# A change to a kernel

A Trainium2 kernel in raw Bass. Each change is traced through the code before it is run; then its result is given, and at the end why.

## The inputs

From the reference program:

~~~python
D_MODEL = 1024
BATCH = 1
SEQ = 512
DEPTH = 1
CHUNK = 64
Q_BLOCK = 128
HEAD_DIM = 64
N_HEADS_SPARSE = 8
N_HEADS_SB = 8
W_SPARSE = N_HEADS_SPARSE * HEAD_DIM
W_SB = N_HEADS_SB * HEAD_DIM
N_IDX_HEADS = 8
IDX_DIM = 64
INDEX_TOPK = 256
N_BUCKETS = 32
MAX_DISTANCE = 128
D_FF = -(-8 * D_MODEL // (3 * 256)) * 256
RMS_EPS = 1e-6
IN_SIZES = (W_SPARSE, W_SPARSE, W_SPARSE,
            N_IDX_HEADS * IDX_DIM, IDX_DIM, N_IDX_HEADS,
            W_SB, W_SB, W_SB,
            D_MODEL, D_MODEL)
IN_WIDTH = sum(IN_SIZES)
kernel_name = 'hybrid_dsa_stickbreaking_block'
_drawn_inputs = setup_inputs
def setup_inputs(seed: int = 0) -> dict:
    key = jax.random.key(seed)
    ks = jax.random.split(key, 16)
    f32 = jnp.float32
    def w(k, shape, fan_in):
        return jax.random.normal(k, shape, f32) * fan_in ** -0.5
    def gain(k):
        return 1.0 + 0.05 * jax.random.normal(k, (DEPTH, D_MODEL), f32)
    return {
        'x': jax.random.normal(ks[0], (BATCH, SEQ, D_MODEL), f32),
        'w_in': w(ks[1], (DEPTH, D_MODEL, IN_WIDTH), D_MODEL),
        'w_branch_sparse': w(ks[2], (DEPTH, W_SPARSE, D_MODEL), W_SPARSE),
        'w_branch_sb': w(ks[3], (DEPTH, W_SB, D_MODEL), W_SB),
        'w_out': w(ks[4], (DEPTH, D_MODEL, D_MODEL), D_MODEL),
        'w_gate_up': w(ks[5], (DEPTH, D_MODEL, 2 * D_FF), D_MODEL),
        'w_down': w(ks[6], (DEPTH, D_FF, D_MODEL), D_FF),
        'g_pre_mix': gain(ks[7]),
        'g_post_mix': gain(ks[8]),
        'g_pre_ffn': gain(ks[9]),
        'g_post_ffn': gain(ks[10]),
        'rel_bias': 0.5 * jax.random.normal(ks[11], (N_BUCKETS, N_HEADS_SPARSE), f32),
    }
def setup_inputs(seed=0):
    import zlib
    import numpy as np
    out = dict(_drawn_inputs(seed))
    spreads = {}
    factors = {}
    for name, (base, spread) in spreads.items():
        noise = np.random.default_rng([zlib.crc32(name.encode()), seed]).standard_normal(out[name].shape)
        drawn = base * np.exp(spread * noise) if base else spread * noise
        out[name] = __import__('jax').numpy.asarray(drawn.astype(out[name].dtype))
    for name, factor in factors.items():
        out[name] = (out[name] * factor).astype(out[name].dtype)
    return out
~~~

## The kernel

This version passes the check below. Parts that the changes do not touch are left out, as marked.

~~~python
import math
from contextlib import ExitStack
import numpy as np
import concourse.bass as bass
from concourse import mybir
F32 = mybir.dt.float32
F32R = mybir.dt.float32r
ACT = mybir.ActivationFunctionType
ALU = mybir.AluOpType
P = 128
D, S = 1024, 512
KC = D // P
TB = S // P
HD = 64
HEADS = 8
# ... lines 16 to 18 left out
FF = -(-8 * D // (3 * 256)) * 256
FC = FF // P
EPS = 1e-6
BUCKETS, MAX_DISTANCE = 32, 128
W = HEADS * HD
# ... lines 24 to 29 left out
KW = HD + HEADS
WARM = 14
RING = 4
T_QKB = 0
T_V = T_QKB + 2
# ... lines 35 to 41 left out
T_DOWN = T_UP + 2 * FC
T_END = T_DOWN + FC
PACK = {4: 0, 3: 512, 1: 896, 2: 1024}
TRI = 1280
ALL = 2 * HEADS
FILL = T_BR - T_FILL
GATES = T_GA - T_FILL
READ = PAIRS + 2
LAST = 4
REPLACED = -3.4e38
OUTSIDE = -3.0e38
MASKED = -1.0e30
FIRST_FILL = 16
STEPS = (5, 8, 1)
ROUNDS = TOPK // 8
FIRST_ROUNDS = 11
def fill_range(i, part):
    first = FIRST_FILL + i * sum(STEPS) + sum(STEPS[:part])
# ... lines 60 to 62 left out
def t5_bucket(rel):
    half = BUCKETS // 2
# ... lines 65 to 70 left out
def bias_runs():
    runs = []
    for e in range(383):
        b = t5_bucket(e - 255)
        if runs and runs[-1][0] == b:
            runs[-1][2] = e + 1
        else:
            runs.append([b, e, e + 1])
    runs[-1][2] = 384
    return runs
def build(nc, first, gain_cols, first_kw, x, w_in, w_branch_sparse, w_branch_sb, w_out, w_gate_up, w_down,
          g_pre_mix, g_post_mix, g_pre_ffn, g_post_ffn, rel_bias, out):
    ctx = ExitStack()
    def sem(name):
        return ctx.enter_context(nc.semaphore(name))
    top = [0]
    def sb(name, cols, dt=F32, rows=P):
        shape = [rows] + (list(cols) if isinstance(cols, (list, tuple)) else [cols])
        t = nc.alloc_sbuf_tensor_at(name, shape, dt, offset=base + top[0])
        top[0] += -(-int(np.prod(shape[1:])) * 4 // 32) * 32
        return t
    base = -(-nc.sbuf_base // 512) * 512
    h_hi, h_lo = sb("h_hi", [KC, S], F32R), sb("h_lo", [KC, S], F32R)
    raw = sb("raw", [4, 1024])
# ... lines 95 to 104 stand in the diff
    rel_t = sb("rel_t", BUCKETS, rows=HEADS)
    rel_far = sb("rel_far", 1, rows=HEADS)
    g_cols = sb("g_cols", KC)
    top[0] = zone1 = -(-top[0] // 512) * 512
    proj = sb("proj", [16, S])
    v_tok = sb("v_tok", [TB, 1024])
    heads_out = top[0]
    o_hi, o_lo = sb("o_hi", [KC, S], F32R), sb("o_lo", [KC, S], F32R)
    score = sb("score", TRI)
    zone2 = top[0]
    e_buf = sb("e_buf", [2, TRI])
# ... lines 116 to 123 left out
    end = top[0]
    top[0] = zone2
    x_in = sb("x_in", [TB, D])
    qi_twice, qi_lo = sb("qi_twice", [HEADS, S], F32R), sb("qi_lo", [HEADS, S], F32R)
    ki_at = top[0]
    ki_both, ki_hi = sb("ki_both", S, F32R), sb("ki_hi", S, F32R)
    kw_raw = sb("kw_raw", [KC, KW])
    assert top[0] <= end
    top[0] = zone2
    wi_t = sb("wi_t", S)
    f_bias, zeros8 = sb("f_bias", 384, rows=HEADS), sb("zeros8", 384, rows=HEADS)
    top[0] = ki_at
    x_square = sb("x_square", D)
    top[0] = w_hi_at + 4 * D
    one_row = sb("one_row", P, rows=1)
    top[0] = w_hi_at + 4 * 3 * D
    g_in = sb("g_in", D, rows=1)
    top[0] = zone2 - 4 * TRI
    kw_hi, kw_lo = sb("kw_hi", [KC, KW], F32R), sb("kw_lo", [KC, KW], F32R)
    assert top[0] <= zone2
    top[0] = zone1
    xg_hi = sb("xg_hi", [KC, S], F32R)
    after_xg = top[0]
    xf = sb("xf", [RING, 1024])
    xg_lo = sb("xg_lo", [KC, S], F32R)
    top[0] = after_xg
    wv_hi, wv_lo = sb("wv_hi", [LAST, 1024], F32R), sb("wv_lo", [LAST, 1024], F32R)
    top[0] = heads_out
# ... lines 152 to 158 stand in the diff
    ends = sb("ends", TRI)
    top[0] = zone1
    wo_hi, wo_lo = sb("wo_hi", [LAST, D], F32R), sb("wo_lo", [LAST, D], F32R)
    wu_hi, wu_lo = sb("wu_hi", [2, D], F32R), sb("wu_lo", [2, D], F32R)
    top[0] = zone1
    wd_hi, wd_lo = sb("wd_hi", [LAST, D], F32R), sb("wd_lo", [LAST, D], F32R)
    top[0] = zone1
    act = sb("act", [FC, S])
    d_hi, d_lo = sb("d_hi", [2, S], F32R), sb("d_lo", [2, S], F32R)
    silu = sb("silu", [2, S])
    y_buf = sb("y_buf", [TB, D])
    g_mix_row, g_out_row, g_ffn_row = sb("g_mix_row", D), sb("g_out_row", D), sb("g_ffn_row", D)
    assert top[0] <= zone2
    top[0] = zone2
    m_hi, m_lo = sb("m_hi", [KC, S], F32R), sb("m_lo", [KC, S], F32R)
    x1 = sb("x1", [TB, D])
    end = max(end, top[0])
    ps = ctx.enter_context(nc.psum_tensor("ps", [P, 8, 512], F32))
    flat = ps[:, :, :].rearrange("p b n -> p (b n)")
    def bank(b, cols=512):
        return ps[:, b, 0:cols]
# ... lines 180 to 184 left out
    def z(s, a, b):
        return flat[:, Z[s] + a:Z[s] + b]
    f_dram = nc.dram_tensor("f_dram", (HEADS, 384), F32, kind="Internal").ap()
    f_copies = nc.dram_tensor("f_copies", (HEADS, P, 384), F32, kind="Internal").ap()
    def sems(*names):
        return [sem(n) for n in names]
    x_in_got, x1_in = sems(*(f"x_in_got{t}" for t in range(TB))), sems(*(f"x1_in{t}" for t in range(TB)))
    small_in, kw_in, g_cols_in, g_row_in = sems("small_in", "kw_in", "g_cols_in", "g_row_in")
    first_in = sems(*(f"first_in{c}" for c in range(KC)))
    xg_hi_done, xg_lo_done, wq_hi0_done, wq_hi_done, wq_lo_done = sems(
        "xg_hi_done", "xg_lo_done", "wq_hi0_done", "wq_hi_done", "wq_lo_done")
    chunk_done, qi_rest_done = sems("chunk_done", "qi_rest_done")
# ... lines 197 to 212 stand in the diff
    qk_hi_done, q_lo_done, k_lo_done = sems("qk_hi_done", "q_lo_done", "k_lo_done")
    v_hi_done, v_lo_done, scores_done = sems("v_hi_done", "v_lo_done", "scores_done")
    out_done, o_hi_done, o_lo_done = sems("out_done", "o_hi_done", "o_lo_done")
    att_rest_done, att_out_done = sems("att_rest_done", "att_out_done")
    ends_done, keep_done, beta_done, scan_done = sems("ends_done", "keep_done", "beta_done", "scan_done")
    a_hi_done, a_lo_done = sems("a_hi_done", "a_lo_done")
    bias_mask_done, logits_done, neg_max_done, exp_done = sems("bias_mask_done", "logits_done", "neg_max_done", "exp_done")
    p_inv_done, probs_done, probs_turned = sems("p_inv_done", "probs_done", "probs_turned")
    sigmoid_done, gated, mixed, summed = sems("sigmoid_done", "gated", "mixed", "summed")
    m_hi_done, m_lo_done = sems("m_hi_done", "m_lo_done")
    silu_done, act_done, d_hi_done, d_lo_done = sems("silu_done", "act_done", "d_hi_done", "d_lo_done")
# ... lines 224 to 233 left out
    def _(sp):
# ... lines 235 to 251 left out
        def pair(d, j, src, first=None):
# ... lines 253 to 258 left out
            for u in range(2):
                dst, s = src(raw[:, at((d % 2) * 2 + u), :], j, u)
                sp.dma_start(dst, s).then_inc(raw_in, 16)
        def cols(w, first, step_j, step_u):
# ... lines 263 to 317 left out
        sp.wait_ge(m_lo_done, KC)
        sp.dma_start(g_mix_row[:, :], g_post_mix[0:1, :].partition_broadcast(P)).then_inc(g_mix_in, 16)
        sp.dma_start(x1[:, 0, :], x_rows[:, 0, :]).then_inc(x1_in[0], 16)
        sp.dma_start(g_ffn_row[:, :], g_pre_ffn[0:1, :].partition_broadcast(P)).then_inc(g_ffn_in, 16)
        sp.dma_start(x1[:, 1, :], x_rows[:, 1, :]).then_inc(x1_in[1], 16)
        pair(T_UP // 2, 0, cols(wup, 0, P, FF))
        for t in (2, 3):
            sp.dma_start(x1[:, t, :], x_rows[:, t, :]).then_inc(x1_in[t], 16)
        pair(T_UP // 2 + 1, 1, cols(wup, 0, P, FF))
        sp.dma_start(g_out_row[:, :], g_post_ffn[0:1, :].partition_broadcast(P)).then_inc(g_out_in, 16)
        with sp.Fori(2, FC) as j:
            pair(j + T_UP // 2, j, cols(wup, 0, P, FF))
        loop(T_DOWN, FC // 2, rows(w_down[0]))
        for t in range(TB - 1):
# ... lines 332 to 338 stand in the diff
    @block.tensor
    def _(pe):
        mm = nc.tensor.matmul
        def weights(t):
            pe.wait_ge(w_hi_done, t + 1)
            pe.wait_ge(w_lo_done, t + 1)
        def chunk_mms(acc, slot, c, first, last, a_hi_, a_lo_, hi=w_hi, lo=w_lo):
# ... lines 346 to 350 left out
        def proj_part(acc, slot, c0, c1, hi=w_hi, lo=w_lo):
# ... lines 352 to 354 left out
        def proj_blocks(i, t0, t1):
            hi, lo = (w_hi, w_lo) if i < 2 else (wu_hi, wu_lo)
# ... lines 357 to 360 left out
        def token_block(t, slot, act_hi_, act_lo_, first, last, hi=w_hi, lo=w_lo):
# ... lines 362 to 366 left out
        def token_tile(slot, act_hi_, act_lo_, first, last, order=range(TB), before=None, signal=None,
                       hi=w_hi, lo=w_lo):
            for i, t in enumerate(order):
                if before:
                    before(i)
                ins = token_block(t, slot, act_hi_, act_lo_, first, last, hi, lo)
# ... lines 373 to 381 stand in the diff
                if before:
                    before(t, i)
                ins = token_block(t, i, *acts[i], False, i == LAST - 1, hi, lo)
                if t == TB - 1:
                    ins.then_inc(tile_done, 1)
                elif i == LAST - 1:
# ... lines 388 to 393 stand in the diff
            ins.then_inc(block_turned, 1)
        def first_part(k, tile, u, t0, t1):
            if t0 == 0:
                weights(tile + u)
            pe.wait_ge(h_lo_done, k * TB + t1)
            ins = proj_blocks(u, t0, t1)
            if t1 == TB:
                ins.then_inc(tile_done, 1)
# ... lines 402 to 409 left out
        pe.wait_ge(const, 2)
# ... lines 411 to 444 left out
        def indexer_scores(h):
# ... lines 446 to 448 left out
            if h == 0:
                pe.wait_ge(qi_rest_done, 1)
                pe.wait_ge(ki_halves_done, 3)
# ... lines 452 to 454 left out
            for b in (3, 2, 1):
                n, rows = (b + 1) * P, slice(b * P, (b + 1) * P)
                dst = z(s, PACK[b + 1], PACK[b + 1] + n)
# ... lines 458 to 460 left out
        def heads_b_steps(first, end):
            for s in range(first, end):
                u, c = s // KC, s % KC
                if c == 0:
                    weights(T_QKB + u)
                    pe.wait_ge(qi_rest_done, u + 1)
                ins = proj_part(bank(u), u, c, c + 1)
# ... lines 468 to 474 stand in the diff
                     ident[HD:KW, HD:KW], start=True, stop=True)
        ins.then_inc(wi_done, 1)
        steps = (4, 8, 11, 14, 16)
        for j in range(PAIRS):
            heads_b_steps(steps[j], steps[j + 1])
            indexer_scores(2 * j)
            indexer_scores(2 * j + 1)
        def v_banks(i):
            if i == 0:
                pe.wait_ge(acc_free, PAIRS + 2)
            else:
                pe.wait_ge(idx_relu, min(HEADS, HEADS - 2 + i))
        for c in range(KC):
            weights(T_V + c)
            hi, lo, slot = value_slot(c)
            ins = token_tile(slot, h_hi[:, c, :], h_lo[:, c, :], c == 0, c == KC - 1,
                             order=(0, 3, 1, 2) if c == 0 else range(TB),
                             before=v_banks if c == 0 else None,
                             signal=v_done if c == KC - 1 else None, hi=hi, lo=lo)
            ins.then_inc(tile_done, 1)
        def fill(first, end):
            for s in range(first, end):
                k, c = s // KC, s % KC
                if c == 0:
# ... lines 499 to 501 left out
                    else:
                        pe.wait_ge(acc_free, READ + k - 1)
                hi, lo, slot = fill_slot(k)
                ins = proj_part(bank(k % 2), slot, c, c + 1, hi, lo)
                if c == KC - 1:
                    ins.then_inc(tile_done, 1)
        def scores(i):
# ... lines 509 to 515 left out
            elif i <= HEADS:
                pe.wait_ge(beta_done, i)
            else:
                pe.wait_ge(logits_done, i - HEADS)
            for b in (3, 2, 0, 1):
                n, a = (b + 1) * P, PACK[b + 1]
# ... lines 522 to 532 stand in the diff
            if i:
                pe.wait_ge(att_out_done, i)
            else:
                pe.wait_ge(va_kept, TB)
                pe.wait_ge(vb_kept, TB)
# ... lines 538 to 585 left out
        for c in range(KC // 2):
            pe.wait_ge(m_lo_done, c + 1)
            weights(T_OUT + c)
            token_tile(c % 2, m_hi[:, c, :], m_lo[:, c, :], c == 0, False,
                       order=(0, 2, 1, 3) if c == 0 else range(TB),
                       before=out_banks if c == 0 else None).then_inc(tile_done, 1)
# ... lines 592 to 602 left out
        def up(j):
            for u in range(2):
                for g in range(2):
# ... lines 606 to 608 left out
                    proj_part(bank(2 * u + g), g, 0, KC).then_inc(tile_done, 1)
        with pe.Fori(1, FC // 2) as j:
            up(j)
        def activations(c):
            pe.wait_ge(d_hi_done, c + 1)
            pe.wait_ge(d_lo_done, c + 1)
        def down(c, u, first, order=range(TB), before=None):
            weights(c + T_DOWN)
            activations(c)
            token_tile(u, d_hi[:, u, :], d_lo[:, u, :], first, False, order=order, before=before).then_inc(tile_done, 1)
        def down_banks(i):
            if i == 0:
                pe.wait_ge(act_done, 1 + FC)
            if i == TB - 1:
                pe.wait_ge(act_done, 2 + FC)
        down(0, 0, True, order=(0, 2, 3, 1), before=down_banks)
        down(1, 1, False)
        with pe.Fori(1, (FC - LAST) // 2) as j:
# ... lines 627 to 633 stand in the diff
        def split(d, u):
            sc.wait_ge(raw_in, d * 32 + 32)
            if not isinstance(d, int) or d >= 1:
                sc.wait_ge(tile_done, d * 2 + (u - 1))
            run(w_hi[:, at(u), :], raw[:, at((d % 2) * 2 + u), :], ACT.Copy).then_inc(w_hi_done, 1)
        def read_out(t, u, slot, scale):
            sc.wait_ge(tile_done, t + 1)
            run(proj[:, at(slot), :], ps[:, at(u), :], ACT.Copy, scale=scale).then_inc(acc_free, 1)
        def split_qk(i):
            g, h = i // 2, i % 2
            r = slice(HD * h, HD * h + HD)
            sc.wait_ge(acc_free, 2 * g + (PAIRS + 2))
            if i >= 2:
                sc.wait_ge(scores_done, i - 1)
            run(q_twice[r, h, :], proj[r, 2 * g, :], ACT.Copy).then_inc(qk_hi_done, 1)
            run(k_both[r, h, :], proj[r, 2 * g + 1, :], ACT.Copy).then_inc(qk_hi_done, 1)
            o = slice(HD - HD * h, P - HD * h)
            run(q_twice[o, h, :], proj[r, 2 * g, :], ACT.Copy).then_inc(qk_hi_done, 1)
        def split_v(g):
# ... lines 653 to 656 left out
            first = (g * P + W) % (2 * W)
            run(v_both[:, :, :, 0:HD], v_tok[:, :, first:first + P].rearrange("p t (h d) -> p h t d", h=2),
                ACT.Copy).then_inc(v_hi_done, 1)
        def square(k, t, src, dst):
            run(dst, src, ACT.Square, accum_out=sumsq[:, k * TB + t:k * TB + t + 1]).then_inc(squared[k], 1)
        def root(k, t):
            i = slice(k * TB + t, k * TB + t + 1)
            sc.wait_ge(var_done[k], t + 1)
            run(std[:, i], var[:, i], ACT.Sqrt).then_inc(root_done[k], 1)
# ... lines 666 to 694 left out
        run(kw_hi[:, :, :], kw_raw[:, :, :], ACT.Copy).then_inc(kw_hi_done, 1)
        split(T_QKB // 2, 0)
        split(T_QKB // 2, 1)
        def split_value(c):
            hi, _, slot = value_slot(c)
            sc.wait_ge(raw_in, (T_V + c) // 2 * 32 + 32)
            if c >= LAST:
                sc.wait_ge(tile_done, T_V + c - LAST + 1 - 2 if c < LAST + 2 else T_V + c - 1)
            run(hi[:, slot, :], raw[:, (T_V + c) % 4, :], ACT.Copy).then_inc(w_hi_done, 1)
        sc.wait_ge(xg_lo_done, KC)
        sc.wait_ge(wq_lo_done, KC)
        split_value(0)
        split_value(1)
# ... lines 708 to 715 stand in the diff
                run(qi_twice[r, 2 * t + h, :], ps[r, t, :], ACT.Copy).then_inc(qi_hi_done, 1)
                run(qi_twice[o, 2 * t + h, :], ps[r, t, :], ACT.Copy).then_inc(qi_hi_done, 1)
        split_value(2)
        split_value(3)
        def keep_sb(j, u, first):
            read_out(first + u, u, j * 2 + u, HD ** -0.5 if u == 0 else 1.0)
        for h in range(HEADS):
# ... lines 723 to 727 left out
            run(relu_buf[:, s, PACK[2]:TRI], z(1 - s, PACK[2], TRI), ACT.Relu, scale=HD ** -0.5).then_inc(idx_relu, 1)
# ... lines 729 to 743 left out
        def split_fill(k):
            hi, _, slot = fill_slot(k)
            sc.wait_ge(raw_in, (T_FILL + k) // 2 * 32 + 32)
            sc.wait_ge(tile_done, T_FILL + k - 2)
            run(hi[:, slot, :], raw[:, (T_FILL + k) % 4, :], ACT.Copy).then_inc(w_hi_done, 1)
        def tile_end(k):
            sc.wait_ge(tile_done, T_FILL + k + 1)
# ... lines 751 to 757 left out
            run(proj[:, slot, :], bank(k % 2), ACT.Copy,
                scale=HD ** -0.5 if k < GATES and k % 2 == 0 else 1.0).then_inc(acc_free, 1)
            if k + 3 < FILL + 2:
                split_fill(k + 3)
        def tiles(first, end):
            for k in tiles_ended(first, end):
                tile_end(k)
        def keep_and_break(i):
# ... lines 766 to 775 stand in the diff
            for b in (3, 2, 0, 1):
                e = e_buf[:, h, PACK[b + 1]:PACK[b + 1] + (b + 1) * P]
                ins = run(e, e, ACT.Exp, bias=neg_max[:, h, b:b + 1], accum_out=p_sum[:, h, b:b + 1])
            ins.then_inc(exp_done, 1)
        def turned_hi(i):
            sc.wait_ge(probs_turned, i + 1)
            run(a_hi[:, :], z(1, 0, TRI), ACT.Copy).then_inc(a_hi_done, 1)
        def att_rest_of(i):
# ... lines 784 to 786 left out
            run(att_rest[:, :], ps[HD:P, 5, :], ACT.Copy).then_inc(att_rest_done, 1)
        def out_hi(i):
            r, chunk = slice(HD * (i % 2), HD * (i % 2) + HD), (i // 2 + PAIRS) % KC
            sc.wait_ge(att_out_done, i + 1)
            run(o_hi[r, chunk, :], att_out[r, :], ACT.Copy).then_inc(o_hi_done, 1)
        def gate(slot):
            sc.wait_ge(acc_free, READ + GATES + slot + 1)
            run(proj[:, slot, :], proj[:, slot, :], ACT.Sigmoid).then_inc(sigmoid_done, 1)
# ... lines 795 to 828 left out
        split(T_OUT // 2, 1)
        split(T_OUT // 2 + 1, 0)
        split(T_OUT // 2 + 1, 1)
        for c in range(KC // 2, KC):
# ... lines 833 to 847 stand in the diff
        def first_norm(t):
            square_out(t)
            root(1, t)
        def second_norm(t):
            square_x1(t)
            root(2, t)
        first_norm(0)
        for u in range(2):
            sc.wait_ge(raw_in, T_UP // 2 * 32 + 32)
            sc.wait_ge(tile_done, T_OUT + KC // 2 - 1 + u)
            run(w_hi[:, u, :], raw[:, (T_UP + u) % 4, :], ACT.Copy).then_inc(w_hi_done, 1)
# ... lines 859 to 861 left out
        for u in range(2):
            run(wu_hi[:, u, :], raw[:, (T_UP + 2 + u) % 4, :], ACT.Copy).then_inc(w_hi_done, 1)
# ... lines 864 to 883 left out
        for u in range(2):
            sc.wait_ge(tile_done, T_UP + u + 1)
            run(w_hi[:, u, :], raw[:, (T_UP + u) % 4, :], ACT.Copy).then_inc(w_hi_done, 1)
            if u == 0:
                run(silu[:, 0, :], bank(0), ACT.Silu).then_inc(silu_done, 1)
        sc.wait_ge(tile_done, T_UP + 3)
        run(silu[:, 1, :], bank(2), ACT.Silu).then_inc(silu_done, 1)
# ... lines 891 to 899 left out
        sc.wait_ge(d_lo_done, 2 * LAST)
        for i in range(LAST):
            c = FC - LAST + i
            sc.wait_ge(raw_in, (T_DOWN + c) // 2 * 32 + 32)
# ... lines 904 to 912 stand in the diff
        nc.gpsimd.memset(one_row[:, :], 1.0).then_inc(const, 1)
        nc.gpsimd.memset(ident[:, :], 0.0).then_inc(const_gp, 1)
        gp.wait_ge(const_gp, 1)
        nc.gpsimd.affine_select(ident[:, :], ident[:, :], pattern=[[-1, P]], base=0, channel_multiplier=1,
                                compare_op=ALU.not_equal, fill=1.0).then_inc(const, 1)
        def split(d, u):
            gp.wait_ge(w_hi_done, d * 2 + (u + 1))
            nc.gpsimd.tensor_tensor(w_lo[:, at(u), :], raw[:, at((d % 2) * 2 + u), :], w_hi[:, at(u), :], sub).then_inc(w_lo_done, 1)
        def split_qk(i, tiles):
            g, h = i // 2, i % 2
            r = slice(HD * h, HD * h + HD)
            gp.wait_ge(w_lo_done, tiles)
            gp.wait_ge(q_lo_done, i + 2)
            gp.wait_ge(qk_hi_done, 3 * i + 1)
            nc.gpsimd.tensor_tensor(q_lo[r, h, :], proj[r, 2 * g, :], q_twice[r, h, :], sub).then_inc(q_lo_done, 1)
            gp.wait_ge(q_lo_done, i + 3)
        def split_v(g):
            gp.wait_ge(v_hi_done, g + 1)
            first = (g * P + W) % (2 * W)
            nc.gpsimd.tensor_tensor(v_both[:, :, :, HD:P], v_tok[:, :, first:first + P].rearrange("p t (h d) -> p h t d", h=2),
                                    v_both[:, :, :, 0:HD], sub).then_inc(v_lo_done, 1)
# ... lines 934 to 954 left out
        for c in range(KC):
            rest_wq(c)
            if c == KC - 1:
                gp.wait_ge(h_hi_done, TB)
                gp.wait_ge(wq_lo_done, KC)
                nc.gpsimd.memset(zeros8[:, :], 0.0).then_inc(const_gp, 1)
                gp.wait_ge(const_gp, 2)
            if c == 3:
                gp.wait_ge(wq_lo_done, c + 1)
                for h in range(2):
                    if h:
                        gp.wait_ge(qi_lo_zeroed, h)
                    nc.gpsimd.memset(qi_lo[HD - HD * h:P - HD * h, h::2, :].bitcast(F32), 0.0).then_inc(qi_lo_zeroed, 1)
                gp.wait_ge(qi_lo_zeroed, 2)
        split(T_QKB // 2, 0)
        split(T_QKB // 2, 1)
        def split_value(c):
# ... lines 972 to 1005 stand in the diff
        split_v(0)
        def split_fill(k):
            hi, lo, slot = fill_slot(k)
            gp.wait_ge(w_hi_done, T_FILL + k + 1)
            nc.gpsimd.tensor_tensor(lo[:, slot, :], raw[:, (T_FILL + k) % 4, :], hi[:, slot, :], sub).then_inc(w_lo_done, 1)
        def tiles(first, end):
            for k in tiles_ended(first, end):
# ... lines 1013 to 1019 left out
        for i in range(ALL):
            first, end = fill_range(i, 0)
# ... lines 1022 to 1042 left out
        for c in range(KC // 2, KC):
            gp.wait_ge(w_hi_done, T_OUT + c + 1)
            nc.gpsimd.tensor_tensor(wo_lo[:, c - KC // 2, :], raw[:, (T_OUT + c) % 4, :], wo_hi[:, c - KC // 2, :],
                                    sub).then_inc(w_lo_done, 1)
        split(T_UP // 2, 0)
        split(T_UP // 2, 1)
        for u in range(2):
            gp.wait_ge(w_hi_done, T_UP + u + 3)
            nc.gpsimd.tensor_tensor(wu_lo[:, u, :], raw[:, (T_UP + 2 + u) % 4, :], wu_hi[:, u, :], sub).then_inc(w_lo_done, 1)
        with gp.Fori(T_UP // 2 + 2, (T_END - LAST) // 2) as d:
            for u in range(2):
                split(d, u)
        gp.wait_ge(d_lo_done, 4 * LAST)
        for i in range(LAST):
# ... lines 1057 to 1065 stand in the diff
        sub = ALU.subtract
        def variance(k, t):
            i = slice(k * TB + t, k * TB + t + 1)
            ve.wait_ge(squared[k], t + 1)
            ts(var[:, i], sumsq[:, i], 1.0 / D, EPS, ALU.mult, ALU.add).then_inc(var_done[k], 1)
        def inverse(k, t):
            i = slice(k * TB + t, k * TB + t + 1)
            ve.wait_ge(root_done[k], t + 1)
            nc.vector.reciprocal(rstd[:, i], std[:, i]).then_inc(inverse_done[k], 1)
            ve.wait_ge(inverse_done[k], t + 1)
        def scale_rows(k, t, dst, src, gain):
            inverse(k, t)
            stt(dst, src, rstd[:, k * TB + t:k * TB + t + 1], gain, ALU.mult, ALU.mult).then_inc(x_normed, 1)
        def rest_turned(k, t):
            ve.wait_ge(h_hi_done, k * TB + t + 1)
            b = 2 * t if k else 4
            tt(h_lo[:, :, t * P:(t + 1) * P], flat[:, b * 512:(b + 2) * 512].rearrange("p (c n) -> p c n", n=P),
               h_hi[:, :, t * P:(t + 1) * P], sub).then_inc(h_lo_done, 1)
        ve.sem_inc(act_done, 2)
        def rest_x(c):
            ve.wait_ge(xg_hi_done, c + 1)
            stt(xg_lo[:, c, :], xf[:, c % RING, 0:S], g_cols[:, c:c + 1], xg_hi[:, c, :], ALU.mult, sub).then_inc(xg_lo_done, 1)
# ... lines 1088 to 1102 left out
                rest_turned(0, c - TB)
        ve.wait_ge(kw_hi_done, 1)
        tt(kw_lo[:, :, :], kw_raw[:, :, :], kw_hi[:, :, :], sub).then_inc(kw_lo_done, 1)
        ve.wait_ge(small_turned, 1)
        far = t5_bucket(-MAX_DISTANCE - 1)
# ... lines 1108 to 1124 stand in the diff
                    ins = ts(w_tok[:, b, :], ps[:, 7, b * HEADS:(b + 1) * HEADS], rstd[:, b:b + 1], None, ALU.mult)
                ins.then_inc(w_tok_done, 1)
            ve.wait_ge(qi_hi_done, 4 * t + 4)
            ve.wait_ge(qi_lo_zeroed, 2)
            for h in range(2):
# ... lines 1130 to 1139 stand in the diff
            for b in (3, 2, 1):
                a, n = PACK[b + 1], (b + 1) * P
                src, w = relu_buf[:, h % 2, a:a + n], w_tok[:, b, h:h + 1]
                if h == 0:
                    ins = ts(score[:, a:a + n], src, w, None, ALU.mult)
# ... lines 1145 to 1149 left out
        def k_rest(i):
# ... lines 1151 to 1153 left out
            tt(k_both[o, h, :], proj[r, 2 * g + 1, :], k_both[r, h, :], sub).then_inc(k_lo_done, 1)
# ... lines 1155 to 1193 left out
        def logits_and_max(i):
# ... lines 1195 to 1206 left out
            ts(neg_max[:, h, :], row_max[:, h, :], -1.0, None, ALU.mult).then_inc(neg_max_done, 1)
# ... lines 1208 to 1216 left out
        def turned_lo(i):
            ve.wait_ge(a_hi_done, i + 1)
            tt(a_lo[:, :], z(1, 0, TRI), a_hi[:, :], sub).then_inc(a_lo_done, 1)
        def sum_out(i):
            r = slice(HD * (i % 2), HD * (i % 2) + HD)
            ve.wait_ge(att_rest_done, i + 1)
            if 2 <= i:
                ve.wait_ge(o_lo_done, i - 1)
            tt(att_out[r, :], ps[0:HD, 5, :], att_rest[:, :], ALU.add).then_inc(att_out_done, 1)
        def rest_out(i):
            r, chunk = slice(HD * (i % 2), HD * (i % 2) + HD), (i // 2 + PAIRS) % KC
# ... lines 1228 to 1233 stand in the diff
        best_eight(FIRST_ROUNDS)
        k_rest(2)
        for i in range(ALL):
            if i + 1 < HEADS:
# ... lines 1238 to 1256 left out
        for c in range(KC):
            u = c % 2
            ve.wait_ge(sigmoid_done, 2 * c + 2 if c else 3)
            ve.wait_ge(tile_done, T_BR + c + 1)
            tt(proj[:, c, :], proj[:, c, :], bank(4 * u + 2), ALU.mult).then_inc(gated, 1)
            tt(proj[:, KC + c, :], proj[:, KC + c, :], bank(4 * u + 3), ALU.mult).then_inc(mixed, 1)
            ve.wait_ge(gated, c + 1)
            ve.wait_ge(mixed, c + 1)
            tt(proj[:, c, :], proj[:, c, :], proj[:, KC + c, :], ALU.add).then_inc(summed, 1)
            ve.wait_ge(summed, c + 1)
# ... lines 1267 to 1291 stand in the diff
        for t in range(2):
            out_sum(t)
            sum_x1(t)
            second_norm(t)
# ... lines 1296 to 1305 left out
        def up(j):
            for u in range(2):
                ve.wait_ge(silu_done, j * 2 + (u + 1))
                ve.wait_ge(tile_done, j * 4 + (T_UP + 2 * u + 2))
                tt(act[:, at(j * 2 + u), :], silu[:, at(u), :], ps[:, 2 * u + 1:2 * u + 2, :], ALU.mult).then_inc(act_done, 1)
        def rest_act(j):
            for u in range(2):
                ve.wait_ge(d_hi_done, j * 2 + (u + 1))
                tt(d_lo[:, at(u), :], act[:, at(j * 2 + u), :], d_hi[:, at(u), :], sub).then_inc(d_lo_done, 1)
# ... lines 1315 to 1317 left out
        up(FC // 2 - 1)
        with ve.Fori(1, (FC - LAST) // 2) as j:
            rest_act(j)
        for i in range(LAST):
            c = FC - LAST + i
            ve.wait_ge(d_hi_done, c + 1)
            tt(h_lo[:, i, :], act[:, c, :], h_hi[:, i, :], sub).then_inc(d_lo_done, 1)
# ... lines 1325 to 1341 stand in the diff
def kernel(**inputs):
    import concourse.bacc as bacc
    from concourse.bass_utils import run_bass_kernel_spmd
    nc = bacc.Bacc("TRN2", target_bir_lowering=False, num_devices=1)
    arrays, args = {}, []
    w = np.asarray(inputs["w_in"][0])
    laid = {"first": np.concatenate([np.asarray(inputs["x"][0]).T, w[:, COL_QI:COL_QI + W]], axis=1).reshape(KC, P, 2 * S),
# ... lines 1349 to 1360 left out
~~~

## The check

Each version is built for the chip and then run in the instruction-level simulator with its race detector on. The run must end, and the outputs must be finite and agree with the reference within bounds. A version can fail by a data race, a semaphore race, a deadlock, NaN or inf, wrong values, a read of memory that it has not written, or a refusal by the build. The simulator fills memory that was never written with NaN and refuses most reads of bytes that still belong to an earlier tile.

## Change 1, to the kernel above

~~~diff
--- before.py
+++ after.py
@@ -95,10 +95,8 @@
     w_hi_at = top[0]
     w_hi, w_lo = sb("w_hi", [2, 1024], F32R), sb("w_lo", [2, 1024], F32R)
     ident = sb("ident", P)
-    big_ident = sb("big_ident", P, F32R)
-    neg_tri = sb("neg_tri", [2, P], F32R)
     rel_in_rows = sb("rel_in_rows", HEADS, rows=BUCKETS)
-    sumsq, var, std, rstd = (sb(n, 4 * TB) for n in ("sumsq", "var", "std", "rstd"))
+    sumsq, var, std, rstd = (sb(n, 4 * TB + 1) for n in ("sumsq", "var", "std", "rstd"))
     max8 = sb("max8", [3, 8])
     w_tok = sb("w_tok", [TB, HEADS])
     row_max, neg_max, p_sum, p_inv = (sb(n, [2, TB]) for n in ("row_max", "neg_max", "p_sum", "p_inv"))
@@ -152,7 +150,6 @@
     wq_hi, wq_lo = sb("wq_hi", [KC, S], F32R), sb("wq_lo", [KC, S], F32R)
     top[0] = heads_out
     relu_buf = sb("relu_buf", [2, TRI])
-    tri_f = sb("tri_f", [2, P])
     top[0] = heads_out
     keep_buf = sb("keep_buf", TRI)
     top[0] = heads_out + 4 * KC * S
@@ -197,16 +194,16 @@
     g_mix_in, g_ffn_in, g_out_in, wsb_in = sems("g_mix_in", "g_ffn_in", "g_out_in", "wsb_in")
     f_out, stored, toep_in = sem("f_out"), sem("stored"), sems("toep_in0", "toep_in1")
     raw_in, w_hi_done, w_lo_done, tile_done = sems("raw_in", "w_hi_done", "w_lo_done", "tile_done")
-    acc_free = sem("acc_free")
+    acc_free, x1_kept = sems("acc_free", "x1_kept")
     squared, var_done, root_done, inverse_done = (
         sems(*(f"{n}{k}" for k in range(4))) for n in ("squared", "var_done", "root_done", "inverse_done"))
     x_normed, block_turned, h_hi_done, h_lo_done = sems("x_normed", "block_turned", "h_hi_done", "h_lo_done")
     block_done, y_normed, x1_done = sems("block_done", "y_normed", "x1_done")
-    y_done = sems("y_done0", "y_done1")
-    const, const_gp, const_ve, tri_in = sems("const", "const_gp", "const_ve", "tri_in")
+    y_done, half_var = sems("y_done0", "y_done1"), sem("half_var")
+    const, const_gp, edges_done = sems("const", "const_gp", "edges_done")
     small_turned, far_kept, small_kept, gain_spread = sems("small_turned", "far_kept", "small_kept", "gain_spread")
     kw_hi_done, kw_lo_done, kw_done, wi_done, w_tok_done = sems("kw_hi_done", "kw_lo_done", "kw_done", "wi_done", "w_tok_done")
-    ki_hi_done, ki_halves_done, qi_hi_done, qi_lo_zeroed = sems("ki_hi_done", "ki_halves_done", "qi_hi_done", "qi_lo_zeroed")
+    wi_t_done, ki_hi_done, ki_halves_done, qi_hi_done, qi_lo_zeroed = sems("wi_t_done", "ki_hi_done", "ki_halves_done", "qi_hi_done", "qi_lo_zeroed")
     idx_scores, idx_relu, idx_summed = sems("idx_scores", "idx_relu", "idx_summed")
     round_max, round_replaced, mask_done, far_masked = sems("round_max", "round_replaced", "mask_done", "far_masked")
     v_done, va_kept, vb_kept = sems("v_done", "va_kept", "vb_kept")
@@ -332,7 +329,7 @@
             sp.wait_ge(y_done[t // 2], t % 2 + 1)
             sp.dma_start(out_rows[:, t, :], x1[:, t, :]).then_inc(stored, 16)
         for n in range(2):
-            sp.wait_ge(y_done[n], 3 - n)
+            sp.wait_ge(y_done[1], 2 + n)
             half = slice(n * 512, (n + 1) * 512)
             sp.dma_start(out_rows[:, TB - 1, half], x1[:, TB - 1, half]).then_inc(stored, 16)
         sp.wait_ge(stored, 16 * (TB + 1))
@@ -373,9 +370,16 @@
                 if signal is not None and i < TB - 1:
                     ins.then_inc(signal, 1)
             return ins
-        def block_by_block(end, hi, lo, acts, ready, before=None, lead=LAST):
+        def block_in_halves(t, hi, lo, acts):
+            for n in range(2):
+                for i, (a_h, a_l) in enumerate(acts):
+                    for p, (a, w) in enumerate(((a_h, hi), (a_h, lo), (a_l, hi))):
+                        ins = mm(bank(2 * t + n), a[:, t * P:(t + 1) * P], w[:, i, n * 512:(n + 1) * 512],
+                                 start=False, stop=i == LAST - 1 and p == 2)
+                ins.then_inc(tile_done if n else block_done, 1)
+        def block_by_block(end, hi, lo, acts, ready, before=None, lead=LAST, blocks=TB):
             steps = [(t, i) for part in ((0, lead), (lead, LAST)) for t in range(2) for i in range(*part)]
-            for t, i in steps + [(t, i) for t in range(2, TB) for i in range(LAST)]:
+            for t, i in steps + [(t, i) for t in range(2, blocks) for i in range(LAST)]:
                 if t == 0:
                     weights(end - LAST + i)
                     ready(i)
@@ -388,6 +392,7 @@
                     ins.then_inc(block_done, 1)
         def turn(k, t, src):
             pe.wait_ge(x_normed, k * TB + t + 1)
+            pe.wait_ge(x1_kept, t + 1)
             for c in range(KC):
                 ins = nc.tensor.transpose(bank(2 * t + c // 4)[:, c % 4 * P:(c % 4 + 1) * P],
                                           src[:, t, c * P:(c + 1) * P], ident[:, :])
@@ -468,7 +473,7 @@
                 if c == KC - 1:
                     ins.then_inc(tile_done, 1)
         heads_b_steps(0, 4)
-        pe.wait_ge(ki_hi_done, 2)
+        pe.wait_ge(wi_t_done, 1)
         pe.wait_ge(small_kept, 1)
         for t in range(TB):
             ins = mm(ps[:, 7, t * HEADS:(t + 1) * HEADS], wi_t[HD:KW, t * P:(t + 1) * P],
@@ -522,11 +527,7 @@
                 mm(z(0, a, a + n), q_twice[:, h, b * P:(b + 1) * P], k_both[:, h, 0:n], start=b > 0, stop=False,
                    skip_group_check=True)
                 ins = mm(z(0, a, a + n), q_lo[:, h, b * P:(b + 1) * P], k_both[:, h, 0:n], start=False,
-                         stop=i >= HEADS, skip_group_check=True)
-            if i < HEADS:
-                for a, n in ((PACK[4] + 3 * P, 1), (PACK[3] + 2 * P, 2), (PACK[2] + P, 1)):
-                    ins = mm(z(0, a, a + n * P), big_ident[:, :], neg_tri[:, 0:n, :].rearrange("p t n -> p (t n)"),
-                             start=False, stop=True, skip_group_check=True)
+                         stop=True, skip_group_check=True)
             ins.then_inc(scores_done, 1)
         def turn_probs(i):
             pe.wait_ge(probs_done, i + 1)
@@ -627,7 +628,8 @@
             for u in range(2):
                 down(j * 2 + u, u, False)
         block_by_block(T_END, wd_hi, wd_lo, [(h_hi[:, i, :], h_lo[:, i, :]) for i in range(LAST)],
-                       lambda i: activations(FC - LAST + i), lead=2)
+                       lambda i: activations(FC - LAST + i), lead=2, blocks=TB - 1)
+        block_in_halves(TB - 1, wd_hi, wd_lo, [(h_hi[:, i, :], h_lo[:, i, :]) for i in range(LAST)])
     @block.scalar
     def _(sc):
         run = nc.scalar.activation
@@ -708,8 +710,7 @@
         for t in range(PAIRS):
             if t == 2:
                 sc.wait_ge(kw_done, 1)
-                run(ki_hi[0:HD, :], ps[0:HD, 6, :], ACT.Copy).then_inc(ki_hi_done, 1)
-                run(wi_t[HD:KW, :], ps[HD:KW, 6, :], ACT.Copy, scale=float(HEADS) ** -0.5).then_inc(ki_hi_done, 1)
+                run(wi_t[HD:KW, :], ps[HD:KW, 6, :], ACT.Copy, scale=float(HEADS) ** -0.5).then_inc(wi_t_done, 1)
             sc.wait_ge(chunk_done, KC)
             for h in range(2):
                 r, o = slice(HD * h, HD * h + HD), slice(HD - HD * h, P - HD * h)
@@ -766,10 +767,16 @@
             sc.wait_ge(scores_done, i + 1)
             if i:
                 sc.wait_ge(probs_done, i)
-            run(keep_buf[:, :], z(0, 0, TRI), ACT.Sigmoid, scale=-1.0).then_inc(keep_done, 1)
+            for b in (3, 2, 0, 1):
+                a, n = PACK[b + 1], (b + 1) * P - 1
+                ins = run(keep_buf[:, a:a + n], z(0, a, a + n), ACT.Sigmoid, scale=-1.0)
+            ins.then_inc(keep_done, 1)
             if i >= 2:
                 sc.wait_ge(probs_turned, i - 1)
-            run(e_buf[:, i % 2, :], z(0, 0, TRI), ACT.Sigmoid).then_inc(beta_done, 1)
+            for b in (3, 2, 0, 1):
+                a, n = PACK[b + 1], (b + 1) * P - 1
+                ins = run(e_buf[:, i % 2, a:a + n], z(0, a, a + n), ACT.Sigmoid)
+            ins.then_inc(beta_done, 1)
         def softmax(i):
             sc.wait_ge(neg_max_done, i - HEADS + 1)
             h = i % 2
@@ -833,15 +840,18 @@
             sc.wait_ge(raw_in, (T_OUT + c) // 2 * 32 + 32)
             sc.wait_ge(m_lo_done, KC)
             run(wo_hi[:, c - KC // 2, :], raw[:, (T_OUT + c) % 4, :], ACT.Copy).then_inc(w_hi_done, 1)
+        def two_banks(t):
+            return ps[:, 2 * t:2 * t + 2, :].rearrange("p b n -> p (b n)")
         def square_sum(k, t, end_tile, blocks):
             if t < TB - 1:
                 sc.wait_ge(block_done, blocks + t + 1)
             else:
                 sc.wait_ge(tile_done, end_tile)
-            square(k, t, ps[:, 2 * t:2 * t + 2, :].rearrange("p b n -> p (b n)"), y_buf[:, t, :])
+            square(k, t, two_banks(t), y_buf[:, t, :])
         def square_x1(t):
             sc.wait_ge(x1_done, t + 1)
-            square(2, t, x1[:, t, :], y_buf[:, t, :])
+            square(2, t, two_banks(t), y_buf[:, t, :])
+            run(x1[:, t, :], two_banks(t), ACT.Copy).then_inc(x1_kept, 1)
         nc.scalar.preload_act_table(ACT.Sqrt)
         def square_out(t):
             square_sum(1, t, T_OUT + KC, 0)
@@ -904,9 +914,17 @@
             run(wd_hi[:, i, :], raw[:, (T_DOWN + c) % 4, :], ACT.Copy).then_inc(w_hi_done, 1)
             run(h_hi[:, i, :], act[:, c, :], ACT.Copy).then_inc(d_hi_done, 1)
         nc.scalar.preload_act_table(ACT.Sqrt)
-        for t in range(TB):
+        for t in range(TB - 1):
             square_sum(3, t, T_END, TB - 1)
             root(3, t)
+        for n in range(2):
+            if n == 0:
+                sc.wait_ge(block_done, 2 * (TB - 1) + 1)
+            else:
+                sc.wait_ge(tile_done, T_END - LAST + 1)
+            k = 4 * TB - 1 + n
+            run(silu[:, n, :], bank(2 * TB - 2 + n), ACT.Square, accum_out=sumsq[:, k:k + 1]).then_inc(squared[3], 1)
+        root(3, TB - 1)
     @block.gpsimd
     def _(gp):
         sub = ALU.subtract
@@ -972,34 +990,31 @@
             hi, lo, slot = value_slot(c)
             gp.wait_ge(w_hi_done, T_V + c + 1)
             nc.gpsimd.tensor_tensor(lo[:, slot, :], raw[:, (T_V + c) % 4, :], hi[:, slot, :], sub).then_inc(w_lo_done, 1)
+        gp.wait_ge(small_kept, 1)
+        for b, first, last in bias_runs():
+            ins = nc.gpsimd.tensor_scalar(f_bias[:, first:last], zeros8[:, first:last], rel_t[:, b:b + 1], None, ALU.add)
+        ins.then_inc(f_out, 1)
+        gp.wait_ge(chunk_done, KC)
+        nc.gpsimd.memset(ends[:, :], 0.0).then_inc(ends_done, 1)
         split_value(0)
         split_value(1)
-        gp.wait_ge(w_lo_done, T_V + 2)
-        gp.wait_ge(chunk_done, KC)
-        nc.gpsimd.memset(tri_f[:, :, :], -1.0).then_inc(const_gp, 1)
-        gp.wait_ge(const_gp, 3)
-        nc.gpsimd.affine_select(tri_f[:, :, :], tri_f[:, :, :], pattern=[[0, 2], [1, P]], base=0, channel_multiplier=-1,
-                                compare_op=ALU.is_ge, fill=0.0).then_inc(tri_in, 1)
-        gp.wait_ge(tri_in, 1)
-        nc.gpsimd.memset(ends[:, :], 0.0).then_inc(ends_done, 1)
         gp.wait_ge(ends_done, 1)
         for b in range(TB):
-            last = PACK[b + 1] + (b + 1) * P - 1
-            ins = nc.gpsimd.memset(ends[:, last:last + 1], 1.0)
+            own = PACK[b + 1] + b * P
+            ins = nc.gpsimd.affine_select(ends[:, own:own + P], ends[:, own:own + P], pattern=[[-1, P]], base=0,
+                                          channel_multiplier=1, compare_op=ALU.not_equal, fill=1.0)
         ins.then_inc(ends_done, 1)
-        split_value(2)
-        split_value(3)
         gp.wait_ge(idx_summed, HEADS)
         gp.wait_ge(ends_done, 2)
-        gp.wait_ge(w_lo_done, T_V + LAST)
+        gp.wait_ge(w_lo_done, T_V + 2)
         for h in range(2):
             if h:
                 gp.wait_ge(q_lo_done, h)
             nc.gpsimd.memset(q_lo[HD - HD * h:P - HD * h, h, :].bitcast(F32), 0.0).then_inc(q_lo_done, 1)
         gp.wait_ge(q_lo_done, 2)
-        split_qk(0, T_V + LAST)
-        split_qk(1, T_V + LAST)
-        for c in range(LAST, KC):
+        split_qk(0, T_V + 2)
+        split_qk(1, T_V + 2)
+        for c in range(2, KC):
             split_value(c)
         split(T_FILL // 2, 0)
         split(T_FILL // 2, 1)
@@ -1057,9 +1072,9 @@
             t = T_END - LAST + i
             gp.wait_ge(w_hi_done, t + 1)
             nc.gpsimd.tensor_tensor(wd_lo[:, i, :], raw[:, t % 4, :], wd_hi[:, i, :], sub).then_inc(w_lo_done, 1)
-        for t, cols in ((0, D), (1, D), (TB - 1, 512)):
+        for t in range(2):
             gp.wait_ge(y_normed, TB + t + 1)
-            nc.gpsimd.tensor_tensor(x1[:, t, 0:cols], x1[:, t, 0:cols], y_buf[:, t, 0:cols], ALU.add).then_inc(y_done[0], 1)
+            nc.gpsimd.tensor_tensor(x1[:, t, :], x1[:, t, :], y_buf[:, t, :], ALU.add).then_inc(y_done[0], 1)
     @block.vector
     def _(ve):
         stt, tt, ts = nc.vector.scalar_tensor_tensor, nc.vector.tensor_tensor, nc.vector.tensor_scalar
@@ -1108,17 +1123,14 @@
         nc.vector.tensor_copy(rel_far[:, :], ps[0:HEADS, 7, far:far + 1]).then_inc(far_kept, 1)
         ve.wait_ge(far_kept, 1)
         ts(rel_t[:, :], ps[0:HEADS, 7, 0:BUCKETS], rel_far[:, 0:1], None, sub).then_inc(small_kept, 1)
-        ve.wait_ge(const_gp, 2)
-        ve.wait_ge(small_kept, 1)
-        for b, first, last in bias_runs():
-            ins = ts(f_bias[:, first:last], zeros8[:, first:last], rel_t[:, b:b + 1], None, ALU.add)
-        ins.then_inc(f_out, 1)
         for t in range(PAIRS):
             if t == 2:
-                ve.wait_ge(ki_hi_done, 2)
+                ve.wait_ge(kw_done, 1)
+                nc.vector.tensor_copy(ki_hi[0:HD, :], ps[0:HD, 6, :]).then_inc(ki_hi_done, 1)
+                nc.vector.tensor_copy(ki_both[0:HD, :], ps[0:HD, 6, :]).then_inc(ki_halves_done, 1)
+                nc.vector.tensor_copy(ki_hi[HD:P, :], ps[0:HD, 6, :]).then_inc(ki_halves_done, 1)
+                ve.wait_ge(ki_hi_done, 1)
                 tt(ki_both[HD:P, :], ps[0:HD, 6, :], ki_hi[0:HD, :], sub).then_inc(ki_halves_done, 1)
-                nc.vector.tensor_copy(ki_both[0:HD, :], ki_hi[0:HD, :]).then_inc(ki_halves_done, 1)
-                nc.vector.tensor_copy(ki_hi[HD:P, :], ki_hi[0:HD, :]).then_inc(ki_halves_done, 1)
             if t == PAIRS - 1:
                 ve.wait_ge(wi_done, 1)
                 for b in range(TB):
@@ -1130,10 +1142,6 @@
                 r = slice(HD * h, HD * h + HD)
                 ins = tt(qi_lo[r, 2 * t + h, :], ps[r, t, :], qi_twice[r, 2 * t + h, :], sub)
             ins.then_inc(qi_rest_done, 1)
-        ve.wait_ge(tri_in, 1)
-        nc.vector.tensor_copy(neg_tri[:, :, :], tri_f[:, :, :]).then_inc(const_ve, 1)
-        ve.wait_ge(const, 2)
-        ts(big_ident[:, :], ident[:, :], -MASKED, None, ALU.mult).then_inc(const_ve, 1)
         ve.wait_ge(w_tok_done, 1)
         for h in range(HEADS):
             ve.wait_ge(idx_relu, h + 1)
@@ -1228,6 +1236,12 @@
             ve.wait_ge(o_hi_done, i + 1)
             ve.wait_ge(o_lo_done, i)
             tt(o_lo[r, chunk, :], att_out[r, :], o_hi[r, chunk, :], sub).then_inc(o_lo_done, 1)
+        for b in range(TB):
+            last = PACK[b + 1] + (b + 1) * P - 1
+            nc.vector.memset(e_buf[:, :, last:last + 1], 0.0)
+            ins = nc.vector.memset(keep_buf[:, last:last + 1], 0.0)
+        ins.then_inc(edges_done, 1)
+        ve.wait_ge(edges_done, 1)
         ve.wait_ge(ends_done, 2)
         kept_after(0)
         break_probs(0)
@@ -1267,25 +1281,25 @@
             nc.vector.tensor_copy(m_hi[:, c, :], proj[:, c, :]).then_inc(m_hi_done, 1)
             ve.wait_ge(m_hi_done, c + 1)
             tt(m_lo[:, c, :], proj[:, c, :], m_hi[:, c, :], sub).then_inc(m_lo_done, 1)
-        def scale_sum(k, norm, t, gain):
+        def two_banks(t):
+            return ps[:, 2 * t:2 * t + 2, :].rearrange("p b n -> p (b n)")
+        def scale_sum(dst, norm, t, gain):
             inverse(norm, t)
-            stt(y_buf[:, t, :], ps[:, 2 * t:2 * t + 2, :].rearrange("p b n -> p (b n)"),
-                rstd[:, norm * TB + t:norm * TB + t + 1], gain[:, :], ALU.mult, ALU.mult).then_inc(y_normed, 1)
-        def residual(k, t, done):
-            ve.wait_ge(y_normed, k * TB + t + 1)
-            tt(x1[:, t, :], x1[:, t, :], y_buf[:, t, :], ALU.add).then_inc(done, 1)
+            stt(dst, two_banks(t), rstd[:, norm * TB + t:norm * TB + t + 1], gain[:, :],
+                ALU.mult, ALU.mult).then_inc(y_normed, 1)
         ve.wait_ge(g_mix_in, 16)
         ve.wait_ge(g_ffn_in, 16)
         def scale_out(t):
-            scale_sum(0, 1, t, g_mix_row)
+            scale_sum(two_banks(t), 1, t, g_mix_row)
         def norm_x1(t):
-            scale_rows(2, t, y_buf[:, t, :], x1[:, t, :], g_ffn_row[:, :])
+            scale_rows(2, t, y_buf[:, t, :], two_banks(t), g_ffn_row[:, :])
         def out_sum(t):
             variance(1, t)
             scale_out(t)
         def sum_x1(t):
             ve.wait_ge(x1_in[t], 16)
-            residual(0, t, x1_done)
+            ve.wait_ge(y_normed, t + 1)
+            tt(two_banks(t), two_banks(t), x1[:, t, :], ALU.add).then_inc(x1_done, 1)
         def second_norm(t):
             variance(2, t)
             norm_x1(t)
@@ -1325,17 +1339,23 @@
         ve.wait_ge(g_out_in, 16)
         for t in range(TB - 1):
             variance(3, t)
-            scale_sum(1, 3, t, g_out_row)
-        residual(1, TB - 2, y_done[1])
-        variance(3, TB - 1)
-        inverse(3, TB - 1)
-        t, i = TB - 1, 3 * TB + TB - 1
-        for n in range(2):
-            half = slice(n * 512, (n + 1) * 512)
-            stt(y_buf[:, t, half], bank(2 * t + n), rstd[:, i:i + 1], g_out_row[:, half], ALU.mult, ALU.mult).then_inc(y_normed, 1)
+            scale_sum(y_buf[:, t, :], 3, t, g_out_row)
+        ve.wait_ge(x1_kept, TB)
+        ve.wait_ge(y_normed, TB + TB - 1)
+        tt(x1[:, TB - 2, :], x1[:, TB - 2, :], y_buf[:, TB - 2, :], ALU.add).then_inc(y_done[1], 1)
+        t, i = TB - 1, 4 * TB - 1
+        halves = [slice(n * 512, (n + 1) * 512) for n in range(2)]
+        ve.wait_ge(squared[3], TB)
+        tt(y_buf[:, t, halves[0]], bank(2 * t), g_out_row[:, halves[0]], ALU.mult).then_inc(y_normed, 1)
+        ts(var[:, i + 1:i + 2], sumsq[:, i:i + 1], 1.0 / D, EPS, ALU.mult, ALU.add).then_inc(half_var, 1)
+        ve.wait_ge(half_var, 1)
+        ve.wait_ge(squared[3], TB + 1)
+        ts(var[:, i:i + 1], sumsq[:, i + 1:i + 2], 1.0 / D, var[:, i + 1:i + 2], ALU.mult, ALU.add).then_inc(var_done[3], 1)
+        tt(y_buf[:, t, halves[1]], bank(2 * t + 1), g_out_row[:, halves[1]], ALU.mult).then_inc(y_normed, 1)
+        inverse(3, t)
         ve.wait_ge(y_normed, 2 * TB + 1)
-        half = slice(512, D)
-        tt(x1[:, t, half], x1[:, t, half], y_buf[:, t, half], ALU.add).then_inc(y_done[1], 1)
+        for half in halves:
+            stt(x1[:, t, half], y_buf[:, t, half], rstd[:, i:i + 1], x1[:, t, half], ALU.mult, ALU.add).then_inc(y_done[1], 1)
     ctx.close()
 _INS = ["x", "w_in", "w_branch_sparse", "w_branch_sb", "w_out", "w_gate_up", "w_down",
         "g_pre_mix", "g_post_mix", "g_pre_ffn", "g_post_ffn", "rel_bias"]
~~~

### Trace

1. Hunks in order.
 - SBUF: `big_ident`, `neg_tri`, `tri_f` go; `sumsq, var, std, rstd` grow from 16 to 17 columns.
 - Semaphores: `x1_kept`, `half_var`, `edges_done`, `wi_t_done` added; `const_ve`, `tri_in` removed.
 - SP: the last two stores wait on `y_done[1]` at 2 and 3.
 - PE: `block_in_halves` does token block 3 of the down projection; `turn` waits on `x1_kept`; `wi_t_done` replaces `ki_hi_done`; the mask matmuls go.
 - ACT: `ki_hi` copy removed; sigmoids skip each block's last column; `square_x1` reads PSUM and copies x1; the last block is squared in halves.
 - Pool: builds `f_bias`; `ends` becomes diagonals; `split_value(2)`, `(3)` move later; the third x1 addition goes.
 - DVE: makes the `ki` halves from bank 6; zeroes edge columns; residual one runs in PSUM; new tail.

2. Does stick-breaking stay masked? The removed mask put -1e30 at j >= p. There keep was 1 and beta 0, and the old `ends` was 1 at each block's last column. The scan lines are left out. Since the old keep at a last column was 1, an added end would give the neighbouring block's state plus 1, so a mult/max scan running backwards is what fits the passing code. The new select has value p - j, `not_equal`, fill 1, so `ends` is 1 at j = p of `PACK[b+1] + b*P`. Keep is 0 at the last column: state 0 there, 0 down to the diagonal, 1 at the diagonal, then products. Probability is beta[j] times state[j+1]: zero for j >= p, and 1*beta at j = p-1. At the last column `e_buf` is 0, so the next block's state cannot leak. For row 127 the diagonal is the last column, state 1, as needed. If the scan writes `keep_buf` in place, only row 127 leaves 1 in a last column; the next head takes max(prev, 1) = 1. Consistent for every head.

3. Do the partial sigmoids miss columns? Blocks have n = 511, 383, 127, 255 from 0, 512, 896, 1024; the omitted ones are 511, 895, 1023, 1279. The memsets name exactly those, in both halves of `e_buf`. Softmax for later heads rewrites whole blocks. ACT and the memsets touch disjoint columns, so no ordering between them is needed.

4. What did the edge bytes hold? `e_buf` starts at `zone2`, over `wi_t` (0 to 2048), `f_bias` (2048 to 3584), `zeros8` (3584 to 5120). Column 511 is the end of `wi_t`; its PE read is before `wi_done`, which DVE awaits. Column 895 is byte 3580, `f_bias` column 383; 1023 and 1279 lie in `zeros8`. Pool now reads `zeros8`, and SP stores `f_bias`. The memsets precede `ve.wait_ge(ends_done, 2)`, so that wait does not protect them. The DVE calls before them are partly left out. `k_rest` for the first heads must precede `kept_after(0)`, and a V evacuation by DVE would follow V weights that Pool splits after `f_bias`. This stays an unresolved risk, not a shown race. `keep_buf` covers `relu_buf`: DVE waited on all `idx_relu`, which covers ACT's writes, and its own reads are covered by its wait on `idx_summed` 8, in the left-out lines.

5. Pool order. `f_bias` needs `small_kept` 1 (DVE) and `zeros8`, already ended by `gp.wait_ge(const_gp, 2)`. All of it is on partitions 0-7, one Q7 core. `ends` sits at `heads_out` + 16384, over `wq_lo`; `chunk_done` KC ends those PE reads. `wv_hi, wv_lo` end at zone1 + 49152 = `heads_out`, no overlap. `ends_done` 1 precedes the selects, which read and rewrite the memset's bytes.

6. Does delaying V splits 2 and 3 deadlock? PE runs heads B and all indexer scores before the V loop, using only `T_QKB` weights, so `idx_summed` 8 arrives without them. `split_qk(0)` needs `acc_free` 6, which PE's `v_banks(0)` also needs before any V tile. ACT's `split_value(4)` and `(5)` wait on `tile_done` T_V-1 and T_V, met by heads B. `split_value(6)` waits for T_V+5, which in the old order already needed splits after `split_qk(1)`, so ACT cannot have placed it ahead. No cycle appears in the printed lines.

7. Bank 6: ACT reads partitions 64-71 and DVE reads 0-63. The Trainium skill's PSUM page puts collisions at bank × quadrant; quadrant 2 against 0 and 1 is clean. `ki_hi[0:HD]` is awaited before the subtraction, and PE's `ki_halves_done` 3 still counts three writes. `ki_hi` overlays `x_square`; DVE's variances waited on those squares.

8. Does `turn` wait on `x1_kept` at the start of the kernel? `turn` writes `bank(2*t + c//4)`, while `rest_turned` reads bank 4 for k = 0 and 2t only for k nonzero. So `turn` serves the second norm alone. Its wait is met since ACT copies x1 before `root(2, t)`, which precedes `x_normed`.

9. Residual in PSUM. `scale_out` starts after `squared` and `root_done`, so ACT has left banks 2t, 2t+1. `sum_x1` waits on `y_normed` t+1 and `x1_in`. ACT squares and copies after `x1_done`; `norm_x1` starts after ACT's later root, and the PSUM page gives ScalarE a strict FIFO. Thus ACT and DVE do not meet in one bank. Each DVE instruction has one PSUM tensor input and fp32 output, legal. PE overwrites after `x_normed` (DVE) and `x1_kept` (ACT).

10. Down tail counts. Old block 3 gave four `tile_done`; now n = 0 gives `block_done` and n = 1 one `tile_done`. Totals: `block_done` 3 + 3 + 1 = 7, ACT waits for 2*3+1 = 7; `tile_done` reaches T_END-4+1, the awaited value. ACT squares bank 6 while PE writes bank 7: separate banks. Weights for block 3 were awaited at t = 0.

11. DVE tail. `squared[3]` 4 frees bank 6, 5 frees bank 7. `var[16]` = first half/D + EPS, ended by `half_var`; `var[15]` adds the second half. Root and inverse use index 15 with counts 4. `y_normed` is 4, then 5, 6, 7, then 8, 9; the waits for 7 and 2*TB+1 = 9 match. The output is y*g*rstd + x1, the same algebra. `y_done[1]` is 1, 2, 3; SP waits 1, 2, 3. Pool makes `y_done[0]` 1, 2. `x1_kept` 4 covers DVE's x1 reads; Pool's are ordered through `squared[3]` and `y_normed`.

12. Space falls: 512 + 1024 bytes leave the fixed region and 128 enter.

13. No printed line yields a failure. The riskiest new access is the edge memset over `f_bias` and `zeros8`; its closing line lies in left-out DVE code before it. The PSUM reuse is closed by `pe.wait_ge(x1_kept, t + 1)`. The forecast is a pass, with a data race as the likeliest miss.

Verdict before the run: it passes the check (chance of passing: 75 in 100).

### Result

The version failed with a data race.

~~~text
RaceCondition: Single-core race (core 0)
WRITE(e_buf_74) without proper synchronization with prior op READ(zeros8_95) which is Pool instruction #22, but this WRITE is only synchronized with Pool instructions through #21.
Prior Instruction I-4468 :  PL TensorScalarPtr wait:S[small_kept]>=1 out=[dt.float32@f_bias_94_set:[[384, 8], [1, 165]]] in=[dt.float32@zeros8_95_set:[[384, 8], [1, 165]], dt.float32@rel_t_66_set+15:[[32, 8], [1, 1]]] op0=AluOpType.add reverse0=False op1=AluOpType.bypass reverse1=False apply_transpose=False is_tensor_scalar_addr=False is_scalar_tensor_tensor=False is_tensor_tensor_scan=False negate_second_output=False 
Current Instruction I-5162 : DVE Memset out=[dt.float32@e_buf_74_set+1023:[[2560, 128], [1280, 2]]] mode=Const constant=0 
~~~

## Trying a fix

Step 4 found it: DVE's I-5162 writes column 1023, `zeros8` column 127, which Pool's I-4468 (#22) reads; DVE is covered only through #21. Waiting on `ends_done` before the memsets covers Pool; `keep_done` should also cover SP's read of `f_bias` column 383.

~~~diff
--- before.py
+++ after.py
@@ -1237,4 +1237,6 @@
             ve.wait_ge(o_lo_done, i)
             tt(o_lo[r, chunk, :], att_out[r, :], o_hi[r, chunk, :], sub).then_inc(o_lo_done, 1)
+        ve.wait_ge(ends_done, 2)
+        ve.wait_ge(keep_done, 1)
         for b in range(TB):
             last = PACK[b + 1] + (b + 1) * P - 1
@@ -1243,5 +1245,4 @@
         ins.then_inc(edges_done, 1)
         ve.wait_ge(edges_done, 1)
-        ve.wait_ge(ends_done, 2)
         kept_after(0)
         break_probs(0)
~~~

Pool raises `ends_done` after all its `f_bias` work. ACT's first beta sigmoid has no wait after the keep sigmoid, and the passing version wrote all of `f_bias` there, so `keep_done` 1 likely carries the order after SP's store. `kept_after(0)` likely waits for the same count, so no new cycle is expected; no count or space changes. The larger risk is a second fault hidden behind this race, in the PSUM residual or the tail. Chance of passing: 82 in 100.

The patched version passed the check.

The run confirms that with the two waits before the memsets the reported race is gone and that no deadlock or wrong value follows; the patched version was not run on a chip. It cures the fault and keeps the change whole. It gives up the overlap of the edge memsets with ACT's first keep sigmoid. That `keep_done` covers SP's store is a guess at left-out lines, which no run tested alone.

## Why change 1 failed

The rule comes from the message: a write needs ordering after the other engine's read of the same bytes. In the passing kernel DVE built `f_bias` itself and had no edge memsets, so no DVE write of this kind met a Pool read. Change 1 moved the bias runs to Pool and added the early writer.

On a chip the engines are equally unordered, as the overview page of the Trainium skill warns. Yet the named write puts 0.0 over 0.0. The neighbouring overlap, column 895 on `f_bias` column 383, could lose an edge zero if Pool wrote late; likely Pool is far ahead. Harm is unclear, not run.

The trace in hindsight. Step 4 found the exact overlap, and noted that the `ends_done` wait comes too late. It then went wrong by leaning on supposed orderings: that `k_rest` precedes, and that "a V evacuation by DVE would follow V weights". The first was tied to no Pool increment after the bias runs. The second was, through the `w_lo_done` of the V splits, but no printed line puts that evacuation before the memsets, and the run showed that no wait there reached the bias runs. Step 13 repeated it as "its closing line lies in left-out DVE code before it", a line that nobody had shown to exist.

The printed code gave the contrary signs: `split_qk` on ACT signals `qk_hi_done` for `i` below 2 after one wait of its own, on `acc_free`; the idx path, as far as it is printed, reaches Pool only through work issued before the runs, such as the `T_QKB` splits; and the only printed Pool wait near the memsets follows them. An overlap between two engines with no closing wait should have been the finding, not a residual risk. Column 895 in `f_bias`, also listed there, is a second overlap, with Pool's write and SP's read. The patched version puts `ends_done` before that memset for Pool's write and leans on `keep_done` for SP's read.

To carry over. When a change moves the producer of a scratch buffer to another engine and adds an early write to a buffer overlaid on it, find the wait, direct or through other engines, that covers the new engine's last access before that write; an overlap without such a wait counts as a race.
